# A change to a kernel

A Trainium2 kernel in Tile for eight cores. Each change is traced through the code before it is run; then its result is given, and at the end why.

## The inputs

From the reference program:

~~~python
D_MODEL = 2048
BATCH = 1
SEQ = 256
DEPTH = 1
HEAD_DIM = 64
N_MIXERS = 4
GROUP_WIDTH = D_MODEL // N_MIXERS
N_HEADS = GROUP_WIDTH // HEAD_DIM
NSA_KV_HEADS = 2
NSA_GQA = N_HEADS // NSA_KV_HEADS
CMP_LEN = 32
CMP_STRIDE = 16
SLC_LEN = 64
SLC_TOP = 16
WINDOW = 512
FORCE_BONUS = 1.0e3
N_BUCKETS = 32
MAX_DISTANCE = 1024
CONV_W = 3
CHUNK = 128
Q_BLOCK = 128
D_FF = -(-8 * D_MODEL // (3 * 256)) * 256
NEG_INF = -1.0e30
A_Q_COLS = N_HEADS * HEAD_DIM
A_KV_COLS = 6 * NSA_KV_HEADS * HEAD_DIM
A_GATE_COLS = 3 * N_HEADS
B_COLS = 3 * GROUP_WIDTH
C_COLS = 2 * GROUP_WIDTH
D_COLS = 3 * GROUP_WIDTH
SPLIT_POINTS = (A_Q_COLS, A_Q_COLS + A_KV_COLS, A_Q_COLS + A_KV_COLS + A_GATE_COLS, A_Q_COLS + A_KV_COLS + A_GATE_COLS + B_COLS, A_Q_COLS + A_KV_COLS + A_GATE_COLS + B_COLS + C_COLS)
W_IN_COLS = SPLIT_POINTS[-1] + D_COLS
kernel_name = 'hybrid_nsa_conv_sgu_stickbreak'
_drawn_inputs = setup_float32
def setup_float32(seed: int = 0) -> dict:
    key = jax.random.key(0)
    ks = jax.random.split(key, 18)
    f32 = jnp.float32
    def nrm(k, shape, scale):
        return jax.random.normal(k, shape, f32) * scale
    res_scale = (2 * DEPTH) ** -0.5
    return {
        'x': nrm(ks[0], (BATCH, SEQ, D_MODEL), 1.0),
        'w_in': nrm(ks[1], (DEPTH, D_MODEL, W_IN_COLS), D_MODEL ** -0.5),
        'w_out': nrm(ks[2], (DEPTH, D_MODEL, D_MODEL), D_MODEL ** -0.5 * res_scale),
        'norm_mix': 1.0 + nrm(ks[3], (DEPTH, D_MODEL), 0.05),
        'norm_ffn': 1.0 + nrm(ks[4], (DEPTH, D_MODEL), 0.05),
        'q_gain': 1.0 + nrm(ks[5], (DEPTH, HEAD_DIM), 0.05),
        'k_gain': 1.0 + nrm(ks[6], (DEPTH, HEAD_DIM), 0.05),
        'cmp_pos': nrm(ks[7], (DEPTH, 2, CMP_LEN, HEAD_DIM), 0.1),
        'cmp_w1': nrm(ks[8], (DEPTH, 2, CMP_LEN * HEAD_DIM, HEAD_DIM), (CMP_LEN * HEAD_DIM) ** -0.5),
        'cmp_w2': nrm(ks[9], (DEPTH, 2, HEAD_DIM, HEAD_DIM), HEAD_DIM ** -0.5),
        'rel_table': nrm(ks[10], (N_BUCKETS, N_HEADS), 0.5),
        'conv_w': nrm(ks[11], (DEPTH, CONV_W, GROUP_WIDTH), CONV_W ** -0.5),
        'sgu_w': nrm(ks[12], (DEPTH, N_HEADS, CHUNK, CHUNK), CHUNK ** -0.5),
        'sgu_b': 1.0 + nrm(ks[13], (DEPTH, N_HEADS, CHUNK), 0.1),
        'group_gain': 1.0 + nrm(ks[14], (DEPTH, D_MODEL), 0.05),
        'w_ffn_gate': nrm(ks[15], (DEPTH, D_MODEL, D_FF), D_MODEL ** -0.5),
        'w_ffn_up': nrm(ks[16], (DEPTH, D_MODEL, D_FF), D_MODEL ** -0.5),
        'w_ffn_down': nrm(ks[17], (DEPTH, D_FF, D_MODEL), D_FF ** -0.5 * res_scale),
    }
def setup_float32(seed=0):
    import zlib
    import numpy as np
    out = dict(_drawn_inputs(seed))
    spreads = {}
    factors = {'q_gain': 5.058, 'k_gain': 4.855}
    for name, (base, spread) in spreads.items():
        noise = np.random.default_rng([zlib.crc32(name.encode()), seed]).standard_normal(out[name].shape)
        drawn = base * np.exp(spread * noise) if base else spread * noise
        out[name] = __import__('jax').numpy.asarray(drawn.astype(out[name].dtype))
    for name, factor in factors.items():
        out[name] = (out[name] * factor).astype(out[name].dtype)
    return out
def setup_inputs():
    return {k: jnp.asarray(v).astype(jnp.bfloat16) for k, v in setup_float32(0).items()}
~~~

## The kernel

This version passes the check below. Parts that the changes do not touch are left out, as marked.

~~~python
import math
import numpy as np
import ml_dtypes
import concourse.bass as bass
from concourse import mybir
F32 = mybir.dt.float32
BF = mybir.dt.bfloat16
ACT = mybir.ActivationFunctionType
ALU = mybir.AluOpType
# ... lines 10 to 16 stand in the diff
    return {
        "w_out": (None, None, SH),
        "w_ffn_gate": (None, None, SH),
# ... lines 20 to 31 left out
def kernel(tc, ins, outs):
    nc = tc.nc
    V, S, G, P = nc.vector, nc.scalar, nc.gpsimd, nc.tensor
    consts = np.zeros((128, 512), np.float32)
# ... lines 36 to 40 left out
    onehot = np.zeros((33, 384), np.float32)
# ... lines 42 to 52 left out
    with (
        tc.sbuf_pool(name="wt", bufs=1) as wp,
        tc.sbuf_pool(name="sb", bufs=1) as sp,
        tc.psum_pool(name="ps", bufs=1) as pp_,
    ):
        pid_s = nc.sync.partition_id()
        pid_g = nc.gpsimd.partition_id()
        pid_v = nc.vector.partition_id()
        def T(shape, dt, name):
            return sp.tile(shape, dt, name=name)
# ... lines 63 to 71 stand in the diff
        cst = T([128, 512], BF, "cst")
        nc.sync.dma_start(out=cst[:, 0:128], in_=consts[:, 0:128])
        ident, dmask, triu = cst[:, 0:128], cst[:, 128:384], cst[:, 384:512]
        rows0 = T([16, 128], BF, "rows0")
        nc.sync.dma_start(out=rows0[:], in_=ins["norm_mix"][0].rearrange("(c p) -> c p", p=128))
        xt = [wp.tile([128, 2048], BF, name=f"xt{h}", tag=f"xt{h}") for h in range(2)]
        junk = wp.tile([128, 2048], BF, name="junk", tag="junk")
        wA = wp.tile([128, 16, 163], BF, name="wA")
        wB = wp.tile([128, 16, 512], BF, name="wB", tag="wB")
        for j in range(2):
            nc.sync.dma_start(out=xt[0][:, 1024 * j : 1024 * j + 1024], in_=x_d[0:128, 1024 * j : 1024 * j + 1024])
        for q in range(4):
            sl = slice(4 * q, 4 * q + 4)
            nc.sync.dma_start(out=wB[:, sl, :], in_=win[:, sl, bass.ds(pid_s * 512 + 1304, 512)])
            nc.sync.dma_start(out=wA[:, sl, :], in_=win[:, sl, bass.ds(pid_s * 163, 163)])
            if q == 0:
                nc.sync.dma_start(out=xt[1][:], in_=x_d[128:256, :])
        rows = T([32, 128], BF, "rows")
        G.memset(rows[:], 0.0)
        tabc = T([33, 1], BF, "tabc")
        G.memset(tabc[:], 1.0)
        mhalf = T([128, 8], F32, "mhalf")
        G.memset(mhalf[:], -0.5)
        G.dma_start(out=tabc[0:32, :], in_=ins["rel_table"][:, :])
        oh = T([33, 384], BF, "oh")
        G.dma_start(out=oh[:], in_=onehot[:, :])
        G.dma_start(out=rows[0:2, :], in_=ins["norm_ffn"][0].rearrange("(c p) -> c p", p=128)[bass.ds(pid_g * 2, 2), :])
        G.dma_start(out=rows[2:6, 0:64], in_=ins["group_gain"][0].rearrange("(m c) -> m c", m=4)[:, bass.ds(pid_g * 64, 64)])
        G.dma_start(out=rows[6:9, 0:64], in_=ins["conv_w"][0])
        qkg = T([128, 2, 64], BF, "qkg")
        G.dma_start(out=qkg[:, 0, :], in_=ins["q_gain"][0:1, :].to_broadcast([128, 64]))
        G.dma_start(out=qkg[:, 1, :], in_=ins["k_gain"][0:1, :].to_broadcast([128, 64]))
        pos = T([32, 128], BF, "pos")
        G.dma_start(out=pos[:].rearrange("l (i d) -> l i d", i=2), in_=ins["cmp_pos"][0].rearrange("i l d -> l i d"))
        w2 = T([128, 128], BF, "w2")
        sguw = T([128, 128], BF, "sguw")
# ... lines 108 to 114 stand in the diff
        G.dma_start(out=sguw[:], in_=ins["sgu_w"][0, 0])
        G.dma_start(out=cst[:, 128:512], in_=consts[:, 128:512])
        G.dma_start(out=sgub[:], in_=ins["sgu_b"][0])
        G.memset(ones[:], 1.0)
        tmask = T([128, 1], F32, "tmask")
        gps = PSB([128, 48], BF, "gps")
        P.transpose(gps[:, 0:16], rows0[:], ident[0:16, 0:16])
        gmix = T([128, 16], F32, "gmix")
        V.tensor_copy(gmix[:], gps[:, 0:16])
        def rsqrt(out, in_, scale, eps):
            n = in_.shape[-1]
            tmp = sp.tile([in_.shape[0], n], F32, name="rs_tmp", tag=f"rs{n}_{in_.shape[0]}", bufs=3)
            G.tensor_scalar(tmp[:], in_, scale, eps, ALU.mult, ALU.add)
            G.tensor_tensor(out=out, in0=tmp[:], in1=mhalf[0 : in_.shape[0], 0:n], op=ALU.pow)
        xT = [T([128, 16, 128], BF, f"xT{h}") for h in range(2)]
        rstd = [T([128, 1], F32, f"rstd{h}") for h in range(2)]
        ssx = [T([128, 1], F32, f"ssx{h}") for h in range(2)]
        def xpose(h):
            for b in range(4):
                tp = PSB([128, 4, 128], BF, "xtp")
                for c in range(4):
                    P.transpose(tp[:, c, :], xt[h][:, (4 * b + c) * 128 : (4 * b + c + 1) * 128], ident)
                for c in range(4):
                    k = 4 * b + c
                    if c % 2 == 0:
                        V.tensor_scalar(xT[h][:, k, :], tp[:, c, :], gmix[:, k : k + 1], None, ALU.mult)
                    else:
                        S.activation(xT[h][:, k, :], tp[:, c, :], ACT.Copy, scale=gmix[:, k : k + 1])
        accs = []
        def stage1(h, q):
            accB, accA = accs[h]
# ... lines 146 to 172 stand in the diff
                    mybir.DependencyInfo(mybir.DependencyClass.Sync, mybir.DependencyReason.DATA),
                    reason="keep few bulk loads in flight",
                )
            chain.append(d)
        for i in range(2):
            bulk(
# ... lines 179 to 181 left out
        W = T([128, 256], BF, "W")
        nc.sync.dma_start(out=W[:], in_=toep[127 : 127 + 383 * 128].rearrange("(p f) -> p f", p=128)[:, 0:256])
        wo = wp.tile([128, 4, 4, 256], BF, name="wo")
# ... lines 185 to 191 left out
        rsqrt(rstd[0][:], ssx[0][:], 1.0 / 2048, 1e-6)
        rsqrt(rstd[1][:], ssx[1][:], 1.0 / 2048, 1e-6)
# ... lines 194 to 200 left out
        rM = [T([128, 4, 512], BF, f"rM{h}") for h in range(2)]
# ... lines 202 to 205 left out
        sX = [T([128, 256], BF, f"sX{h}") for h in range(2)]
        sS = [T([128, 1], F32, f"sS{h}") for h in range(2)]
        rS = [T([128, 8, 1], F32, f"rS{h}") for h in range(2)]
        rX = [T([128, 8, 256], BF, f"rX{h}") for h in range(2)]
        sH = [T([128, 6, 128], BF, f"sH{h}") for h in range(2)]
        rHa = [T([128, 8, 384], BF, f"rHa{h}") for h in range(2)]
        rHb = [T([128, 8, 256], BF, f"rHb{h}") for h in range(2)]
        rHc = [T([128, 4, 128], BF, f"rHc{h}") for h in range(2)]
# ... lines 214 to 220 stand in the diff
                inc = 0
                for dst, src, kind, pat, kw in pairs:
                    inc += cc.remote_dma_broadcast_einops(dst, src, remote_sem=sem, **{kind: pat}, **kw)
                cc.wait_inc(sem, inc, acquire=[p[0] for p in pairs])
            AGP = "R p f -> S p R f"
            stage1(1, 0)
            for q in range(1, 4):
                for h in range(2):
                    stage1(h, q)
                if q == 2:
                    gp2 = PSB([128, 48], BF, "gp2")
                    P.transpose(gp2[:, 0:32], rows[:], ident[0:32, 0:32])
                    pst = PSB([128, 32], BF, "pst")
                    P.transpose(pst[:], pos[:], ident[0:32, 0:32])
                    sgt = PSB([128, 128], BF, "sgt")
                    P.transpose(sgt[:], sguw[:], ident)
            for h in range(2):
                S.activation(sB[h][:], accs[h][0][:], ACT.Copy, scale=rstd[h][:])
                V.tensor_scalar(sA[h][:], accs[h][1][:, 0:163], rstd[h][:], None, ALU.mult)
                xchg([
                    (rA[h][:], sA[h][:], "repeat", AGP, {}),
                    (rB[h][:], sB[h][:].rearrange("p (s c) -> p s c", s=8), "rearrange", "R p S c -> S p R c", {}),
                ])
            def mark(i):
# ... lines 245 to 251 stand in the diff
            wd_b = wp.tile([128, 8, 256], BF, name="wd_b", tag="xt0")
            wd_c = wp.tile([128, 4, 256], BF, name="wd_c", tag="junk")
            dsrc = ins["w_ffn_down"][0].rearrange("(r k) n -> r k n", r=8)
            def loads():
                seq = [(wo[:, m : m + 2].rearrange("p m a n -> p m (a n)"), wo_src[:, m : m + 2], 1.6, None) for m in (0, 2)]
                for tg, tu_, lo, n, d, tag in ((wga, wua, 0, 384, 1.2, "wa"), (wgb, wub, 384, 320, 1.0, "wb")):
                    for q in range(4):
                        sl = slice(4 * q, 4 * q + 4)
                        seq.append((tg[:, sl, :], gsrc[:, sl, lo : lo + n], d, None))
                        seq.append((tu_[:, sl, :], usrc[:, sl, lo : lo + n], d, tag if q == 3 else None))
                for r in range(8):
                    seq.append((wd_a[:, 4 * r : 4 * r + 4, :], dsrc[r, 0:512, :].rearrange("(c p) n -> p c n", p=128), 0.8, None))
                seq.append((wd_b[:], dsrc[:, 512:640, :].rearrange("r p n -> p r n"), 1.6, None))
                seq.append((
# ... lines 266 to 268 left out
                after = m1
                for i, (o, src, d, tag) in enumerate(seq):
                    if i == GATE1:
                        yield "wait", "mark1"
                        after = gates[0]
                    if i == GATE2:
# ... lines 275 to 281 stand in the diff
                    if tag:
                        yield "set", tag, 2.0
            gates = [None, None]
            done = {}
            def drive(chains, lat=0.16):
                free, live = {}, []
                for prio, t, gen in chains:
                    live.append([prio, t, gen, next(gen)])
                while live:
                    best = None
                    for c in live:
                        step = c[3]
                        if step[0] == "wait":
                            if step[1] not in done:
# ... lines 296 to 302 stand in the diff
                    step = c[3]
                    if step[0] == "wait":
                        c[1] = start
# ... lines 306 to 313 stand in the diff
            gv = T([128, 32], F32, "gv")
            gffn, ggain, cw = gv[:, 0:2], gv[0:64, 2:6], gv[0:64, 6:9]
            gq = T([128, 64], F32, "gq")
            sguT = T([128, 128], BF, "sguT")
            posT = T([32 * 4, 32], BF, "posT")
            pbt = T([128, 2], BF, "pbt")
            prow = T([1, 2, 128], BF, "prow")
            def consts1():
                yield "V", 0.1
                V.tensor_copy(gv[:], gp2[:, 0:32])
                yield "V", 0.2
                V.tensor_tensor(out=gq[:], in0=qkg[:, 0, :], in1=qkg[:, 1, :], op=ALU.mult)
                V.tensor_scalar(gq[:], gq[:], 0.125, None, ALU.mult)
                yield "set", "gq", 0
                yield "V", 0.1
                V.tensor_copy(posT[:], pst[:])
                yield "V", 0.2
                V.tensor_tensor(out=sguT[:], in0=sgt[:], in1=triu, op=ALU.mult)
                yield "set", "sguT", 0
                yield "V", 0.1
                V.tensor_scalar(w2[:], w2[:], 0.5, None, ALU.mult)
                yield "P", 0.9
                pb = PSB([128, 1], F32, "pb")
# ... lines 337 to 342 left out
                pbr = PSB([1, 2, 128], BF, "pbr")
                for j in range(2):
                    P.transpose(pbr[:, j, :], pbt[:, j : j + 1], ident)
                yield "V", 0.2
                V.tensor_copy(prow[:], pbr[:])
                yield "set", "prow", 0
            kvs = [T([128, 7, 64], BF, f"kvs{h}") for h in range(2)]
            qT = [T([64, 128], BF, f"qT{h}") for h in range(2)]
            ksT = T([64, 2, 256], BF, "ksT")
            dkT = T([64, 256], BF, "dkT")
            zT = T([64, 258], F32, "zT")
            V.memset(zT[:, 0:2], 0.0)
            cvT = T([128, 256], BF, "cvT")
            kcT = T([64, 16], BF, "kcT")
            vcn = [T([16, 64], BF, f"vcn{h}") for h in range(2)]
            guv = [T([128, 128], BF, f"guv{h}") for h in range(2)]
            uT = [T([64, 128], BF, f"uT{h}") for h in range(2)]
            bT = [T([64, 5, 128], BF, f"bT{h}") for h in range(2)]
            sqm = [T([64, 4, 128], BF, f"sqm{h}") for h in range(2)]
            rAf = [rA[h][:].rearrange("p r c -> p (r c)") for h in range(2)]
            def gelu2(out, x, shape, name):
                t = sp.tile(shape, F32, name=name + "_t", tag=f"gel{shape[1] // 100}", bufs=2)
                tt = t[:, 0 : x.shape[-1]]
                yield "S", 0.2
                S.activation(tt, x, ACT.Square, scale=0.044715 ** 0.5)
                yield "V", 0.2
                V.scalar_tensor_tensor(out=tt, in0=tt, scalar=1.0, in1=x, op0=ALU.add, op1=ALU.mult)
                yield "S", 0.2
                S.activation(tt, tt, ACT.Tanh, scale=0.7978845608028654)
                yield "V", 0.2
                V.scalar_tensor_tensor(out=out, in0=tt, scalar=1.0, in1=x, op0=ALU.add, op1=ALU.mult)
            def mix_c(h):
# ... lines 375 to 377 left out
                S.activation(vj[:], guv[h][:, 64:128], ACT.Copy, scale=1.0 / 512, accum_out=sC[h][:, 0:1])
                yield "S", 0.25
                S.activation(vj[:], guv[h][:, 64:128], ACT.Square, scale=512 ** -0.5, accum_out=sC[h][:, 1:2])
                yield "G", 0.1
                xchg([(rC[h][:], sC[h][:], "repeat", AGP, {})])
                yield "set", f"x2{h}", 2.0
                yield "P", 0.1
                tu = PSB([64, 128], BF, "tu")
                P.transpose(tu[:], guv[h][:, 0:64], ident)
                yield "V", 0.15
                V.tensor_scalar(uT[h][:], tu[:], 0.5, None, ALU.mult)
                yield "wait", f"x2{h}"
                cs = T([128, 2], F32, f"cst{h}")
                yield "V", 0.1
                V.tensor_reduce(out=cs[:], in_=rC[h][:].rearrange("p r j -> p j r"), axis=AX.X, op=ALU.add)
                var = T([128, 1], F32, f"var{h}")
                yield "V", 0.1
                V.scalar_tensor_tensor(out=var[:], in0=cs[:, 0:1], scalar=cs[:, 0:1], in1=cs[:, 1:2], op0=ALU.mult, op1=ALU.subtract)
# ... lines 396 to 400 left out
                V.tensor_scalar(vn[:], guv[h][:, 64:128], cs[:, 0:1], vr[:], ALU.subtract, ALU.mult)
                yield "wait", "sguT"
# ... lines 403 to 414 left out
            def mix_k(h):
# ... lines 416 to 427 left out
                nc_ = n0 + nb
                yield "wait", "cv0"
                yield "P", 0.9
                cp = PSB([128, 8], F32, "cp")
                for l in range(32):
                    t0 = 16 * n0 + l
                    P.matmul(cp[:, 0:nb], lhsT=w1[:, l, :], rhs=cvT[:, t0 : t0 + 16 * (nb - 1) + 1 : 16], start=l == 0, stop=False)
                yield "wait", "prow"
# ... lines 436 to 441 left out
                cq = PSB([8, 128], F32, "cq")
# ... lines 443 to 446 left out
                S.activation(kj[0:nb, :], cq[0:nb, 0:64], ACT.Square, accum_out=kss[0:nb, :])
# ... lines 448 to 454 left out
                V.tensor_scalar(kcn[0:nb, :], cq[0:nb, 0:64], kr[0:nb, :], None, ALU.mult)
                yield "P", 0.05
                tkc = PSB([64, 8], BF, "tkc")
                P.transpose(tkc[:, 0:nb], kcn[0:nb, :], ident[0:nb, 0:nb])
                yield "V", 0.1
                V.tensor_copy(kcT[:, n0:nc_], tkc[:, 0:nb])
                yield "set", f"k{h}", 0
            def mix_a(h):
                nk, nkb = 128 * (h + 1), h + 1
                nc_ = 7 if h == 0 else 15
                yield "V", 0.2
                V.tensor_copy(
                    kvs[h][:, 2:6, :],
                    rAf[h][:, 768:1280].rearrange("p (i c) -> p i c", i=4)[:, :, bass.ds((pid_v // 4) * 64, 64)],
                )
                yield "V", 0.1
                V.tensor_copy(kvs[h][:, 6, :], rAf[h][:, bass.ds(pid_v * 64, 64)])
                qk = kvs[h][:, 2:7:2, :]
                sq3 = T([128, 3, 64], F32, f"sq3{h}")
                yield "V", 0.25
                V.tensor_tensor(out=sq3[:], in0=qk, in1=qk, op=ALU.mult)
                ss3 = T([128, 3], F32, f"ss3{h}")
                yield "V", 0.25
                V.tensor_reduce(out=ss3[:], in_=sq3[:], axis=AX.X, op=ALU.add)
                r3 = T([128, 3], F32, f"r3{h}")
                yield "G", 1.1
# ... lines 481 to 496 stand in the diff
                yield "wait", "ks0"
                yield "P", 0.5
                sc = PSB([128, 2, 256], F32, "sc")
                for i in range(2):
                    P.matmul(sc[:, i, 0:nk], lhsT=qT[h][:], rhs=ksT[:, i, 0:nk], start=True, stop=False)
                    P.matmul(sc[:, i, 0:nk], lhsT=ident, rhs=W[:, 256 - nk : 256], start=False, stop=True)
                nm = T([128, 3], F32, f"nm{h}")
                yield "V", 0.4
                V.tensor_reduce(out=nm[:, 1:3], in_=sc[:, :, 0:nk], axis=AX.X, op=ALU.max, negate=True)
                ls = T([128, 3], F32, f"ls{h}")
                pr = T([128, 2, nk], BF, f"pr{h}")
# ... lines 508 to 524 stand in the diff
                V.tensor_tensor(out=wl[:, 1:3], in0=wl[:, 1:3], in1=gt[:, 1:3], op=ALU.mult)
                yield "V", 0.35
                for i in range(2):
                    V.tensor_scalar(pr[:, i, :], pr[:, i, :], wl[:, 1 + i : 2 + i], None, ALU.mult)
                yield "P", 0.25 * nkb
                tp = PSB([128, 2, 2, 128], BF, "tp")
                for i in range(2):
                    for b in range(nkb):
                        P.transpose(tp[:, i, b, :], pr[:, i, 128 * b : 128 * b + 128], ident)
# ... lines 534 to 567 stand in the diff
                    for b in range(nkb):
                        P.matmul(oa[:], lhsT=kvs[b][:, 3 + 2 * i, :], rhs=pT[:, i, b, :], start=i == 0 and b == 0, stop=False)
                for b in range(nkb):
                    n = 7 if b == 0 else 8
                    P.matmul(oa[:], lhsT=vcn[b][0:n, :], rhs=pcs[0:n, b, :], start=False, stop=b == nkb - 1)
                yield "S", 0.2
                S.activation(sqm[h][:, 0, :], oa[:], ACT.Square)
                yield "V", 0.2
                V.tensor_scalar(sM[h][:, 0, :], oa[:], ggain[:, 0:1], None, ALU.mult)
                yield "P", 0.1
                qs = PSB([128, 1], F32, "qs")
# ... lines 579 to 582 left out
                xchg([
                    (rM[h][:, :, 0:128], sM[h][:, 0, :], "repeat", "R (l a) f -> S (R l) a f", {"sizes": {"l": 16}}),
                    (rQa[h][:], sQa[h][:], "repeat", AGP, {}),
                ])
                if h == 0:
# ... lines 588 to 593 stand in the diff
                tb = PSB([64, 5, 128], BF, "tb")
                for j, src in enumerate((0, 1, 2, 5, 6)):
                    P.transpose(tb[:, j, :], rB[h][:, src, :], ident)
# ... lines 597 to 599 left out
                S.copy(bT[h][:, 0:4, :], tb[:, 0:4, :])
                yield "set", f"b{h}", 0
                yield "wait", "b0"
                yield "P", 0.5
                zd = PSB([128, 512], F32, "zd")
                P.matmul(zd[:, 0:nk], lhsT=bT[h][:, 3, :], rhs=dkT[:, 0:nk], start=True, stop=False)
                P.matmul(zd[:, 0:nk], lhsT=ident, rhs=dmask[:, 256 - nk : 256], start=False, stop=True)
                om = T([128, nk], F32, f"om{h}")
                yield "S", 0.25
                S.activation(om[:], zd[:, 0:nk], ACT.Tanh, scale=0.0625)
                yield "V", 0.2
                V.tensor_scalar(om[:], om[:], -0.5, 0.5, ALU.mult, ALU.add)
                Fp = T([128, nk + 1], F32, f"Fp{h}")
# ... lines 613 to 619 stand in the diff
                yield "P", 0.1 * nkb
                ta = PSB([128, 2, 128], BF, "ta")
                for b in range(nkb):
                    P.transpose(ta[:, b, :], ad[:, 128 * b : 128 * b + 128], ident)
                aT = T([128, nkb, 128], BF, f"aT{h}")
                yield "S", 0.25
                S.copy(aT[:], ta[:, 0:nkb, :])
                yield "P", 0.1 * nkb
                od = PSB([64, 128], F32, "od")
                for b in range(nkb):
                    P.matmul(od[:], lhsT=rB[b][:, 7, :], rhs=aT[:, b, :], start=b == 0, stop=b == nkb - 1)
                yield "V", 0.2
                V.tensor_scalar(sM[h][:, 3, :], od[:], ggain[:, 3:4], None, ALU.mult)
                yield "S", 0.2
                S.activation(sqm[h][:, 3, :], od[:], ACT.Square)
                yield "set", f"d{h}", 0
            def mix_b(h):
                t0 = 2 + 128 * h
                yield "wait", f"b{h}"
                yield "G", 0.3
                G.tensor_tensor(out=zT[:, t0 : t0 + 128], in0=bT[h][:, 1, :], in1=bT[h][:, 2, :], op=ALU.mult)
# ... lines 641 to 654 stand in the diff
                V.tensor_scalar(sM[h][:, 1, :], y[:], ggain[:, 1:2], None, ALU.mult)
                yield "set", f"bb{h}", 0
            def mix_q(h):
                yield "wait", f"bb{h}"
                yield "wait", f"c{h}"
                yield "wait", f"d{h}"
                yield "P", 0.1
                qs = PSB([128, 3], F32, "qs3")
# ... lines 663 to 667 left out
                xchg([
                    (rM[h][:, :, 128:512], sM[h][:, 1:4, :].rearrange("p m t -> p (m t)"), "repeat", "R (l a) f -> S (R l) a f", {"sizes": {"l": 16}}),
                    (rQb[h][:], sQb[h][:], "repeat", AGP, {}),
# ... lines 671 to 716 stand in the diff
                rf = T([128, 1], F32, f"rf{h}")
                for piece, (n, wg, wu) in enumerate(((384, wga, wua), (320, wgb, wub))):
                    yield "wait", "w" + "ab"[piece]
                    for k in range(16):
                        yield "P", 2 * n / 1950 - 0.2
                        if k == 0:
                            ga = PSB([128, 512], F32, "ga")
                            ua = PSB([128, 512], F32, "ua")
                        lh = rX[h][:, k // 2, 128 * (k % 2) : 128 * (k % 2) + 128]
# ... lines 726 to 731 stand in the diff
                        rsqrt(rf[:], sf[:], 1.0 / 2048, 1e-6)
                    yield "set", f"f{h}{piece}", 0
                    fin[h][piece] = (ga, ua, rf)
            fin = [[None, None], [None, None]]
            def ffn_out(h, piece):
                yield "wait", f"f{h}{piece}"
                n = (384, 320)[piece]
                ga, ua, rf = fin[h][piece]
                sg = sp.tile([128, 384], BF, name="sg", tag="sg", bufs=2)
                yield "S", 0.5
                S.activation(sg[:, 0:n], ga[:, 0:n], ACT.Silu, scale=rf[:])
                hid = sp.tile([128, 384], BF, name="hid", tag="hid", bufs=2)
                yield "V", 0.5
                V.scalar_tensor_tensor(out=hid[:, 0:n], in0=ua[:, 0:n], scalar=rf[:], in1=sg[:, 0:n], op0=ALU.mult, op1=ALU.mult)
                yield "P", 0.25
                th = PSB([128, 3, 128], BF, "th")
                if piece == 0:
                    for j in range(3):
                        P.transpose(th[:, j, :], hid[:, 128 * j : 128 * j + 128], ident)
# ... lines 751 to 753 left out
                    xchg([(rHa[h][:], sH[h][:, 0:3, :].rearrange("p a t -> p (a t)"), "repeat", AGP, {})])
                    yield "set", f"x5a{h}", 4.0
                else:
                    for j in range(2):
                        P.transpose(th[:, j, :], hid[:, 128 * j : 128 * j + 128], ident)
                    P.transpose(th[0:64, 2, :], hid[:, 256:320], ident)
# ... lines 760 to 763 left out
                    xchg([
                        (rHb[h][:], sH[h][:, 3:5, :].rearrange("p a t -> p (a t)"), "repeat", AGP, {}),
                        (rHc[h][:], sH[h][0:64, 5, :], "repeat", "R (l a) f -> S (R l) a f", {"sizes": {"l": 16}}),
                    ])
                    yield "set", f"x5b{h}", 3.5
            def down(h):
                ops = [("a", rHa[h][:, r, 128 * j : 128 * j + 128], wd_a[:, 4 * r + j, :]) for r in range(8) for j in range(3)]
                for r in range(8):
                    for j in range(2):
                        ops.append(("b", rHb[h][:, r, 128 * j : 128 * j + 128], wd_a[:, 4 * r + 3, :] if j == 0 else wd_b[:, r, :]))
                for a in range(4):
                    ops.append(("b", rHc[h][:, a, :], wd_c[:, a, :]))
                yield "wait", "wd"
                for i in range(0, 44, 4):
                    yield "wait", f"x5{ops[i][0]}{h}"
                    yield "P", 0.33
                    if i == 0:
                        acc = PSB([128, 256], F32, "accd")
                    for j in range(i, i + 4):
                        P.matmul(acc[:], lhsT=ops[j][1], rhs=ops[j][2], start=j == 0, stop=j == 43)
                yield "V", 0.4
                V.tensor_tensor(out=sO[h][:], in0=acc[:], in1=x1[h][:], op=ALU.add)
                yield "G", 0.2
                xchg([(rO[h][:], sO[h][:], "repeat", AGP, {})])
                nc.sync.dma_start(out=outs[0][0, 128 * h : 128 * h + 128, :], in_=rO[h][:].rearrange("p r c -> p (r c)"))
            chains = [(0.0, 19.0, consts1()), (0.0, 20.5, loads())]
            for h, t in ((0, 21.3), (1, 22.8)):
                d = 0.5 * h
# ... lines 792 to 797 stand in the diff
        sched.__exit__(None, None, None)
~~~

## The check

Each version is built for the chip and then run in the instruction-level simulator with its race detector on. The run must end, and the outputs must be finite and agree with the reference within bounds. A version can fail by a data race, a semaphore race, a deadlock, NaN or inf, wrong values, a read of memory that it has not written, or a refusal by the build. The simulator fills memory that was never written with NaN and refuses most reads of bytes that still belong to an earlier tile. Tile gives a tile its slot at its first write; tiles of one tag take their slots in the order in which the code first writes them, while other ready work may be reordered; a deadlock over slots is found when the kernel is built.

## Change 1, to the kernel above

~~~diff
--- before.py
+++ after.py
@@ -10,7 +10,7 @@
 AX = mybir.AxisListType
 GROUPS = [list(range(8))]
 NEG = -1.0e30
-GATE1, GATE2 = 9, 12
+GATE1, GATE2 = 7, 10
 DEPTH = 2
 SH = ("core_a", "core_b", "hbm")
 def input_shard_spec():
@@ -63,9 +63,16 @@
         def PS(shape, dt, name, tag, bufs):
             return pp_.tile(shape, dt, name=name, tag=tag, bufs=bufs)
         def PSB(shape, dt, name):
-            return pp_.tile(shape, dt, name=name, tag="ps", bufs=8)
+            return pp_.tile(shape, dt, name=name, tag="ps", bufs=7)
         sched = tc.manual_schedule()
         sched.__enter__()
+        wz = T([128, 512], BF, "wz")
+        V.memset(wz[:], 0.0)
+        wps = pp_.tile([128, 512], F32, name="wps", tag="wps", bufs=1)
+        def warm(n):
+            for _ in range(n):
+                P.matmul(wps[:], lhsT=wz[:, 0:128], rhs=wz[:], start=True, stop=True)
+        warm(7)
         w1 = wp.tile([128, 32, 128], BF, name="w1")
         V.memset(w1[0:64, :, 64:128], 0.0)
         V.memset(w1[64:128, :, 0:64], 0.0)
@@ -108,7 +115,6 @@
         sgub = T([1, 128], BF, "sgub")
         xown = T([128, 2, 256], BF, "xown")
         ones = T([128, 128], BF, "ones")
-        zeros = T([128, 256], F32, "zeros")
         G.memset(w2[:], 0.0)
         for i in range(2):
             G.dma_start(out=w2[64 * i : 64 * i + 64, 64 * i : 64 * i + 64], in_=ins["cmp_w2"][0, i])
@@ -146,27 +152,27 @@
             for k in range(4 * q, 4 * q + 4):
                 P.matmul(accB[:], lhsT=xT[h][:, k, :], rhs=wB[:, k, :], start=k == 0, stop=k == 15)
                 P.matmul(accA[:, 0:163], lhsT=xT[h][:, k, :], rhs=wA[:, k, :], start=k == 0, stop=k == 15)
+        tab = T([33, 128], BF, "tab")
+        V.tensor_copy(tab[:], tabc[:].to_broadcast([33, 128]))
         xpose(0)
         for h in range(2):
             accs.append((PSB([128, 512], F32, "accB"), PSB([128, 512], F32, "accA")))
         stage1(0, 0)
-        xpose(1)
-        for h in range(2):
-            S.activation(junk[:], xt[h][:], ACT.Square, accum_out=ssx[h][:])
-        tab = T([33, 128], BF, "tab")
-        V.tensor_copy(tab[:], tabc[:].to_broadcast([33, 128]))
         rps = PSB([128, 512], F32, "rps")
         P.matmul(rps[:, 0:384], lhsT=tab[:], rhs=oh[:], start=True, stop=True)
         rsb = T([128, 384], BF, "rsb")
         V.tensor_copy(rsb[:], rps[:, 0:384])
         nc.sync.dma_start(out=toep[:].rearrange("(p f) -> p f", p=128), in_=rsb[:])
+        xpose(1)
+        for h in range(2):
+            S.activation(junk[:], xt[h][:], ACT.Square, accum_out=ssx[h][:])
         chain = []
         marks = T([1, 8], F32, "marks")
-        def bulk(out, in_, after=None):
+        def bulk(out, in_, after=None, depth=DEPTH):
             d = nc.sync.dma_start(out=out, in_=in_)
             deps = [after] if after is not None else []
-            if len(chain) >= DEPTH:
-                deps.append(chain[-DEPTH])
+            if len(chain) >= depth:
+                deps.append(chain[-depth])
             for i in deps:
                 tc.add_manual_dep(
                     d.ins, i.ins.name,
@@ -214,7 +220,7 @@
         sO = [T([128, 256], BF, f"sO{h}") for h in range(2)]
         rO = [T([128, 8, 256], BF, f"rO{h}") for h in range(2)]
         shared = [t[:] for h in range(2) for t in (rA[h], rB[h], rC[h], rM[h], rQa[h], rQb[h], rX[h], rS[h], rHa[h], rHb[h], rHc[h], rO[h])]
-        with tc.collective(replica_groups=GROUPS, shared_outs=shared, sems=16) as cc:
+        with tc.collective(replica_groups=GROUPS, shared_outs=shared, sems=18) as cc:
             sems = list(cc.sems)
             def xchg(pairs):
                 sem = sems.pop(0)
@@ -245,7 +251,6 @@
                 return G.memset(marks[0:1, i : i + 1], 0.0)
             m1 = mark(0)
             G.dma_start(out=xown[:], in_=x_d.rearrange("(h p) d -> p h d", p=128)[:, :, bass.ds(pid_g * 256, 256)])
-            G.memset(zeros[:], 0.0)
             G.memset(tmask[:], 1.0)
             G.affine_select(out=tmask[:], in_=tmask[:], pattern=[[0, 1]], compare_op=ALU.is_ge, fill=0.0, base=-31, channel_multiplier=1)
             wd_a = wp.tile([128, 32, 256], BF, name="wd_a", tag="wB")
@@ -275,7 +280,7 @@
                         yield "wait", "mark2"
                         after = gates[1]
                     yield "D", d - 0.1
-                    bulk(o, src, after)
+                    bulk(o, src, after, DEPTH + (i > GATE2))
                     after = None
                     if i == 1:
                         yield "set", "wo", 2.0
@@ -296,7 +301,7 @@
                                 continue
                             start = max(c[1], done[step[1]])
                         else:
-                            start = max(c[1], free.get(step[0], 0.0))
+                            start = max(c[1] + (step[2] if len(step) > 2 else 0.0), free.get(step[0], 0.0))
                         if best is None or start + c[0] < best[0]:
                             best = (start + c[0], start, c)
                     _, start, c = best
@@ -306,8 +311,10 @@
                     elif step[0] == "set":
                         done[step[1]] = c[1] + step[2]
                     else:
+                        if step[0] == "P" and free.get("P", 0) > 0:
+                            warm(int((start - free["P"] - 0.05) / 0.27))
                         free[step[0]] = start + step[1]
-                        c[1] = start + step[1] + lat
+                        c[1] = max(start + step[1] + lat, c[1])
                     c[3] = next(c[2], None)
                     if c[3] is None:
                         live.remove(c)
@@ -481,16 +488,18 @@
                 rsqrt(r3[:], ss3[:], 1.0 / 64, 1e-6)
                 qkn = T([128, 3, 64], BF, f"qkn{h}")
                 yield "wait", "gq"
-                yield "V", 0.5
+                yield "S", 0.15
+                S.activation(qkn[:, 0, :], kvs[h][:, 2, :], ACT.Copy, scale=r3[:, 0:1])
+                yield "V", 0.35, -0.3
                 V.scalar_tensor_tensor(out=qkn[:, 2, :], in0=kvs[h][:, 6, :], scalar=r3[:, 2:3], in1=gq[:], op0=ALU.mult, op1=ALU.mult)
-                for i in range(2):
-                    V.tensor_scalar(qkn[:, i, :], kvs[h][:, 2 + 2 * i, :], r3[:, i : i + 1], None, ALU.mult)
+                V.tensor_scalar(qkn[:, 1, :], kvs[h][:, 4, :], r3[:, 1:2], None, ALU.mult)
                 yield "P", 0.3
                 tq = PSB([64, 3, 128], BF, "tq")
                 for i in range(3):
                     P.transpose(tq[:, i, :], qkn[:, i, :], ident)
                 yield "V", 0.15
                 V.tensor_copy(qT[h][:], tq[:, 2, :])
+                yield "set", f"q{h}", 0
                 yield "V", 0.2
                 V.tensor_copy(ksT[:, :, 128 * h : 128 * h + 128], tq[:, 0:2, :])
                 yield "set", f"ks{h}", 0
@@ -508,17 +517,8 @@
                 for i in range(2):
                     yield "S", 0.35
                     S.activation(pr[:, i, :], sc[:, i, 0:nk], ACT.Exp, bias=nm[:, 1 + i : 2 + i], accum_out=ls[:, 1 + i : 2 + i])
-                gt = T([128, 3], F32, f"gt{h}")
-                yield "V", 0.1
-                V.tensor_copy(gt[:], rAf[h][:, bass.ds(pid_v * 3 + 1280, 3)])
-                yield "S", 0.1
-                S.activation(gt[:], gt[:], ACT.Tanh, scale=0.5)
-                yield "V", 0.1
-                V.tensor_scalar(gt[:], gt[:], 0.5, 0.5, ALU.mult, ALU.add)
-                if h == 0:
-                    yield "V", 0.1
-                    V.tensor_tensor(out=gt[:, 0:1], in0=gt[:, 0:1], in1=tmask[:], op=ALU.mult)
-                wl = T([128, 3], F32, f"wl{h}")
+                yield "wait", f"g{h}"
+                wl, gt = wls[h], gts[h]
                 yield "V", 0.1
                 V.reciprocal(wl[:, 1:3], ls[:, 1:3])
                 yield "V", 0.1
@@ -534,34 +534,8 @@
                 pT = T([128, 2, nkb, 128], BF, f"pT{h}")
                 yield "S", 0.4
                 S.copy(pT[:], tp[:, :, 0:nkb, :])
-                yield "wait", f"k{h}"
-                yield "wait", "k0"
-                yield "P", 0.2
-                scc = PSB([128, 16], F32, "scc")
-                c0 = 159 if h == 0 else 31
-                P.matmul(scc[:, 0:nc_], lhsT=qT[h][:], rhs=kcT[:, 0:nc_], start=True, stop=False)
-                P.matmul(scc[:, 0:nc_], lhsT=ident, rhs=W[:, c0 : c0 + 16 * (nc_ - 1) + 1 : 16], start=False, stop=True)
-                yield "V", 0.1
-                V.tensor_reduce(out=nm[:, 0:1], in_=scc[:, 0:nc_], axis=AX.X, op=ALU.max, negate=True)
-                prc = T([128, 16], BF, f"prc{h}")
-                yield "S", 0.25
-                S.activation(prc[:, 0:nc_], scc[:, 0:nc_], ACT.Exp, bias=nm[:, 0:1], accum_out=ls[:, 0:1])
-                yield "V", 0.1
-                V.reciprocal(wl[:, 0:1], ls[:, 0:1])
-                yield "V", 0.1
-                V.tensor_tensor(out=wl[:, 0:1], in0=wl[:, 0:1], in1=gt[:, 0:1], op=ALU.mult)
-                yield "V", 0.15
-                V.tensor_scalar(prc[:, 0:nc_], prc[:, 0:nc_], wl[:, 0:1], None, ALU.mult)
-                yield "P", 0.2 * nkb
-                tpc = PSB([16, 2, 128], BF, "tpc")
-                for b in range(nkb):
-                    n = 7 if b == 0 else 8
-                    P.transpose(tpc[0:n, b, :], prc[:, 7 * b : 7 * b + n], ident)
-                pcs = T([16, 2, 128], BF, f"pcT{h}")
-                yield "V", 0.15 * nkb
-                for b in range(nkb):
-                    n = 7 if b == 0 else 8
-                    V.tensor_copy(pcs[0:n, b, :], tpc[0:n, b, :])
+                pcs = pcss[h]
+                yield "wait", f"s{h}"
                 yield "P", 0.3 * nkb
                 oa = PSB([64, 128], F32, "oa")
                 for i in range(2):
@@ -588,6 +562,59 @@
                     gates[0] = mark(1)
                     yield "set", "mark1", 0
                 yield "set", f"x3a{h}", 2.3
+            gts = [T([128, 3], F32, f"gt{h}") for h in range(2)]
+            wls = [T([128, 3], F32, f"wl{h}") for h in range(2)]
+            pcss = [T([16, 2, 128], BF, f"pcT{h}") for h in range(2)]
+            def mix_g(h):
+                gt = gts[h]
+                yield "V", 0.1
+                V.tensor_copy(gt[:], rAf[h][:, bass.ds(pid_v * 3 + 1280, 3)])
+                yield "S", 0.1
+                S.activation(gt[:], gt[:], ACT.Tanh, scale=0.5)
+                yield "V", 0.1
+                V.tensor_scalar(gt[:], gt[:], 0.5, 0.5, ALU.mult, ALU.add)
+                if h == 0:
+                    yield "V", 0.1
+                    V.tensor_tensor(out=gt[:, 0:1], in0=gt[:, 0:1], in1=tmask[:], op=ALU.mult)
+                yield "set", f"g{h}", 0
+            def mix_s(h):
+                nk, nkb = 128 * (h + 1), h + 1
+                nc_ = 7 if h == 0 else 15
+                gt = gts[h]
+                nmc = T([128, 1], F32, f"nmc{h}")
+                lsc = T([128, 1], F32, f"lsc{h}")
+                wlc = T([128, 1], F32, f"wlc{h}")
+                yield "wait", f"k{h}"
+                yield "wait", "k0"
+                yield "wait", f"q{h}"
+                yield "P", 0.2
+                scc = PSB([128, 16], F32, "scc")
+                c0 = 159 if h == 0 else 31
+                P.matmul(scc[:, 0:nc_], lhsT=qT[h][:], rhs=kcT[:, 0:nc_], start=True, stop=False)
+                P.matmul(scc[:, 0:nc_], lhsT=ident, rhs=W[:, c0 : c0 + 16 * (nc_ - 1) + 1 : 16], start=False, stop=True)
+                yield "V", 0.1
+                V.tensor_reduce(out=nmc[:], in_=scc[:, 0:nc_], axis=AX.X, op=ALU.max, negate=True)
+                yield "wait", f"g{h}"
+                prc = T([128, 16], BF, f"prc{h}")
+                yield "S", 0.25
+                S.activation(prc[:, 0:nc_], scc[:, 0:nc_], ACT.Exp, bias=nmc[:], accum_out=lsc[:])
+                yield "V", 0.1
+                V.reciprocal(wlc[:], lsc[:])
+                yield "V", 0.1
+                V.tensor_tensor(out=wlc[:], in0=wlc[:], in1=gt[:, 0:1], op=ALU.mult)
+                yield "V", 0.15
+                V.tensor_scalar(prc[:, 0:nc_], prc[:, 0:nc_], wlc[:], None, ALU.mult)
+                yield "P", 0.2 * nkb
+                tpc = PSB([16, 2, 128], BF, "tpc")
+                for b in range(nkb):
+                    n = 7 if b == 0 else 8
+                    P.transpose(tpc[0:n, b, :], prc[:, 7 * b : 7 * b + n], ident)
+                pcs = pcss[h]
+                yield "V", 0.15 * nkb
+                for b in range(nkb):
+                    n = 7 if b == 0 else 8
+                    V.tensor_copy(pcs[0:n, b, :], tpc[0:n, b, :])
+                yield "set", f"s{h}", 0
             def mix_d(h):
                 nk, nkb = 128 * (h + 1), h + 1
                 yield "P", 0.5
@@ -613,7 +640,7 @@
                 yield "G", 0.1
                 G.memset(Fp[:, nk : nk + 1], 1.0)
                 yield "V", 0.5
-                V.tensor_tensor_scan(out=Fp[:, 0:nk][:, ::-1], data0=om[:, ::-1], data1=zeros[:, 0:nk], initial=1.0, op0=ALU.mult, op1=ALU.add)
+                V.tensor_tensor_scan(out=Fp[:, 0:nk][:, ::-1], data0=om[:, ::-1], data1=wz[:, 0:nk], initial=1.0, op0=ALU.mult, op1=ALU.add)
                 ad = T([128, nk], BF, f"ad{h}")
                 yield "V", 0.3
                 V.tensor_tensor(out=ad[:], in0=Fp[:, 1 : nk + 1], in1=Fp[:, 0:nk], op=ALU.subtract)
@@ -641,14 +668,14 @@
                 yield "set", f"z{h}", 0
                 yield "wait", "z0"
                 y = T([64, 128], F32, f"y{h}")
-                yield "V", 0.2
-                V.tensor_scalar(y[:], zT[:, t0 - 2 : t0 + 126], cw[:, 0:1], None, ALU.mult)
-                yield "V", 0.25
-                V.scalar_tensor_tensor(out=y[:], in0=zT[:, t0 - 1 : t0 + 127], scalar=cw[:, 1:2], in1=y[:], op0=ALU.mult, op1=ALU.add)
-                yield "V", 0.25
-                V.scalar_tensor_tensor(out=y[:], in0=zT[:, t0 : t0 + 128], scalar=cw[:, 2:3], in1=y[:], op0=ALU.mult, op1=ALU.add)
-                yield "V", 0.2
-                V.tensor_tensor(out=y[:], in0=y[:], in1=bT[h][:, 0, :], op=ALU.mult)
+                yield "G", 0.4
+                G.tensor_scalar(y[:], zT[:, t0 - 2 : t0 + 126], cw[:, 0:1], None, ALU.mult)
+                yield "G", 0.4
+                G.scalar_tensor_tensor(out=y[:], in0=zT[:, t0 - 1 : t0 + 127], scalar=cw[:, 1:2], in1=y[:], op0=ALU.mult, op1=ALU.add)
+                yield "G", 0.4
+                G.scalar_tensor_tensor(out=y[:], in0=zT[:, t0 : t0 + 128], scalar=cw[:, 2:3], in1=y[:], op0=ALU.mult, op1=ALU.add)
+                yield "G", 0.4
+                G.tensor_tensor(out=y[:], in0=y[:], in1=bT[h][:, 0, :], op=ALU.mult)
                 yield "S", 0.2
                 S.activation(sqm[h][:, 1, :], y[:], ACT.Square)
                 yield "V", 0.2
@@ -671,46 +698,61 @@
                 ])
                 yield "set", f"x3b{h}", 3.2
             x1 = [T([128, 256], F32, f"x1{h}") for h in range(2)]
+            accw = [[None] * 4 for h in range(2)]
+            def wout_mm(h, part):
+                yield "wait", "wo"
+                yield "wait", f"x3{part}{h}"
+                for m in ((1, 2, 3) if part == "b" else (0,)):
+                    yield "P", 0.55
+                    acc = PSB([128, 256], F32, "acco")
+                    for a in range(4):
+                        P.matmul(acc[:], lhsT=rM[h][:, a, 128 * m : 128 * m + 128], rhs=wo[:, m, a, :], start=a == 0, stop=a == 3)
+                    accw[h][m] = acc
+                    yield "set", f"w{h}{m}", 0
             def wout(h):
                 rms = T([128, 4], F32, f"rms{h}")
                 rg = T([128, 4], F32, f"rg{h}")
+                xb = T([128, 256], BF, f"xb{h}")
                 prev = xown[:, h, :]
-                yield "wait", "wo"
                 for part, ms in (("b", (1, 2, 3)), ("a", (0,))):
                     rQ = rQb[h] if part == "b" else rQa[h]
                     lo, hi = ms[0], ms[-1] + 1
                     yield "wait", f"x3{part}{h}"
                     yield "V", 0.1
                     V.tensor_reduce(out=rms[:, lo:hi], in_=rQ[:].rearrange("p r m -> p m r"), axis=AX.X, op=ALU.add)
-                    yield "G", 0.2 + 0.3 * len(ms)
+                    yield "G", 0.4 + 0.2 * len(ms)
                     rsqrt(rg[:, lo:hi], rms[:, lo:hi], 1.0 / 512, 1e-6)
                     for m in ms:
-                        yield "P", 0.5
-                        acc = PSB([128, 256], F32, "acco")
-                        for a in range(4):
-                            P.matmul(acc[:], lhsT=rM[h][:, a, 128 * m : 128 * m + 128], rhs=wo[:, m, a, :], start=a == 0, stop=a == 3)
-                        yield "V", 0.35
-                        V.scalar_tensor_tensor(out=x1[h][:], in0=acc[:], scalar=rg[:, m : m + 1], in1=prev, op0=ALU.mult, op1=ALU.add)
+                        yield "wait", f"w{h}{m}"
+                        if m == 0:
+                            yield "V", 0.4
+                            V.scalar_tensor_tensor(out=xb[:], in0=accw[h][m][:], scalar=rg[:, m : m + 1], in1=prev, op0=ALU.mult, op1=ALU.add)
+                        yield "V", 0.4, (-0.16 if m == 0 else 0.0)
+                        V.scalar_tensor_tensor(out=x1[h][:], in0=accw[h][m][:], scalar=rg[:, m : m + 1], in1=prev, op0=ALU.mult, op1=ALU.add)
                         prev = x1[h][:]
-                xb = T([128, 256], BF, f"xb{h}")
-                yield "V", 0.15
-                V.tensor_copy(xb[:], x1[h][:])
-                xj = sp.tile([128, 256], BF, name="xj", tag="xj", bufs=1)
-                yield "S", 0.4
-                S.activation(xj[:], x1[h][:], ACT.Square, accum_out=sS[h][:])
-                yield "P", 0.2
+                yield "set", f"x1{h}", 0
+                yield "P", 0.2, -0.4
                 tx = PSB([128, 2, 128], BF, "tx")
                 for j in range(2):
                     P.transpose(tx[:, j, :], xb[:, 128 * j : 128 * j + 128], ident)
-                yield "V", 0.4
-                for j in range(2):
-                    V.tensor_scalar(sX[h][:, 128 * j : 128 * j + 128], tx[:, j, :], gffn[:, j : j + 1], None, ALU.mult)
+                yield "S", 0.25
+                S.activation(sX[h][:, 128:256], tx[:, 1, :], ACT.Copy, scale=gffn[:, 1:2])
+                yield "V", 0.2, -0.4
+                V.tensor_scalar(sX[h][:, 0:128], tx[:, 0, :], gffn[:, 0:1], None, ALU.mult)
                 yield "G", 0.2
-                xchg([(rX[h][:], sX[h][:], "repeat", AGP, {}), (rS[h][:], sS[h][:], "repeat", AGP, {})])
+                xchg([(rX[h][:], sX[h][:], "repeat", AGP, {})])
                 if h == 0:
                     gates[1] = mark(2)
                     yield "set", "mark2", 0
                 yield "set", f"x4{h}", 3.2
+            def wout_s(h):
+                yield "wait", f"x1{h}"
+                xj = sp.tile([128, 256], BF, name="xj", tag="xj", bufs=1)
+                yield "S", 0.4
+                S.activation(xj[:], x1[h][:], ACT.Square, accum_out=sS[h][:])
+                yield "G", 0.1
+                xchg([(rS[h][:], sS[h][:], "repeat", AGP, {})])
+                yield "set", f"xs{h}", 2.0
             def gate_up(h):
                 yield "wait", f"x4{h}"
                 sf = T([128, 1], F32, f"sf{h}")
@@ -726,6 +768,7 @@
                         P.matmul(ga[:, 0:n], lhsT=lh, rhs=wg[:, k, :], start=k == 0, stop=k == 15)
                         P.matmul(ua[:, 0:n], lhsT=lh, rhs=wu[:, k, :], start=k == 0, stop=k == 15)
                     if piece == 0:
+                        yield "wait", f"xs{h}"
                         yield "V", 0.1
                         V.tensor_reduce(out=sf[:], in_=rS[h][:].rearrange("p r o -> p (r o)"), axis=AX.X, op=ALU.add)
                         yield "G", 0.7
@@ -792,6 +835,7 @@
                 chains += [
                     (0.0 + d, t, mix_k(h)), (0.0 + d, t, mix_a(h)), (0.1 + d, t + 0.3, mix_c(h)), (0.1 + d, t + 0.3, mix_d(h)),
                     (0.3 + d, t, mix_b(h)), (0.0 + d, t, mix_q(h)), (0.0 + d, t, wout(h)),
+                    (0.0 + d, t, mix_g(h)), (0.0 + d, t, mix_s(h)), (0.0 + d, t, wout_mm(h, "a")), (0.1 + d, t, wout_mm(h, "b")), (0.3 + d, t, wout_s(h)),
                     (1.0 + d, t, gate_up(h)), (0.7 + d, t, ffn_out(h, 0)), (0.7 + d, t, ffn_out(h, 1)), (2.0 + d, t, down(h)),
                 ]
             drive(chains)
~~~

### Trace

1. Hunks in order.
 - GATE1/GATE2 become 7/10.
 - Tag "ps" goes from 8 to 7 bufs; new `wz` [128,512] BF, `wps` (tag "wps", one bank) and `warm(n)`.
 - `zeros` is removed; `tab` and the `rps` block move earlier.
 - `bulk` takes `depth`.
 - `sems=18`.
 - `drive` reads a third field and calls `warm`.
 - `mix_a`: `qkn[:,0,:]` on S, `set q`; gates move to `mix_g`, the compressed branch to `mix_s`.
 - The scan reads `wz`.
 - `mix_b`: four ops move to G.
 - `wout` splits into `wout_mm`, `wout`, `wout_s`; `gate_up` waits `xs`.

2. PSUM total: 7 "ps" banks plus one for `wps` is 8. "ps" with 8 filled PSUM before, so no other bank was in use. `wps` is [128,512] F32, 2 KiB, one bank. Its matmuls read `wz`, written by `V.memset(wz[:], 0.0)` first. It is never read, and all its writers are TensorE with one full row tile, so they write in issue order. Closed.

3. Do 7 slots last through the prologue? `gps` is freed by the `gmix` copy. `xpose(0)` writes four `xtp` tiles, each read by V and S. `accs` takes 4 slots at `stage1`, or at `stage1(1,0)` for h=1. `rps` is one, read into `rsb`; `xpose(1)` rotates the rest. After q==2, `gp2`, `pst`, `sgt` are written: 4+3 = 7, exactly the pool. No new "ps" tile is written before `sB[h]`/`sA[h]` evacuate the accumulators, and those evacuations need only `stage1` and `rstd`. Closed, with no slack.

4. Moved `tab`/`rps`: `tabc` is filled by `G.memset` and the `rel_table` DMA, `oh` by its DMA, both issued above. `toep` is still stored before `W` loads from it. Nothing in the block reads `xT[1]` or `ssx`. Closed.

5. `drive`. A "wait" is judged before the third field is used. A "set" step has three fields, so `c[1] + step[2]` now delays when a set such as `("set", "x20", 2.0)` is chosen. Does that break an order? The set stores `done = c[1] + step[2]` with `c[1]` untouched, and waiters stay blocked until it is chosen. Only emission order moves. Negative fields such as -0.4 move the modelled start, but a generator's instructions still follow its own order, so `P.transpose(tx...)` is emitted after the V write of `xb`. `warm` with a negative count runs zero times. Closed.

6. Can every wait be met? `best` would be None if all chains waited.
 - `g{h}`: `mix_g` has no waits.
 - `q{h}`: set in `mix_a` after `gq`, before its wait on `s{h}`.
 - `s{h}`: `mix_s` needs k, k0, q, g; none needs s.
 - `w{h}{m}`: `wout_mm` needs "wo" and x3 only.
 - `x1{h}` by `wout`, `xs{h}` by `wout_s`.
 - Loads: "wo" at i=1; mark1 at i=7, from `mix_a(0)`, which needs no gate/up weight; mark2 at i=10, from `wout(0)`, which needs "wo" only. "wa" is set at i=9 (items 2..9), "wb" at i=17.
 Closed.

7. Semaphores: calls to `xchg` are 2 in the prologue, then per h: mix_c, mix_a, mix_q, wout, ffn_out twice, down, making 2+14 = 16. `wout_s` adds 2: 18, the new `sems`. Each exchange pops its own semaphore. `rX` and `rS` now have separate ones; `rS` is read after `yield "wait", f"xs{h}"`, after its `wait_inc` with acquire. Closed.

8. Bulk depth: at i=11 the dependency becomes `chain[-3]`, when the chain is longer than 3. These are pacing edges; Tile's data edges remain for the reused tags "wB", "xt0", "junk". Closed.

9. Moved reads. `gts`, `wls`, `pcss` are bound before `drive` runs any generator. `wl[:,1:3]` is written by the reciprocal before the multiply; column 0 has no reader left. `nmc`, `lsc`, `wlc` are each written before being read. `pcs[0:n,b,:]` is written for n=7 (b=0) and 8 (b=1), exactly what `oa` reads. `vcn[b]` was covered by k{h}, k0; `s{h}` follows both waits. `tmask` is written by G before the chains. Closed.

10. `qkn`: S handles i=0 from `kvs[h][:,2,:]` with `r3[:,0:1]`; V handles i=1 from index 4 with `r3[:,1:2]`, and index 2 as before. Same values. Closed.

11. `xb` at m=0: it reads `accw[h][0]` and `prev` = `x1[h]` after m=1,2,3, before the next op updates `x1` in place; same expression, rounded to BF. The old copy gave the same value. Closed.

12. `tx` is one bank read by S (j=1) and V (j=0). Could the two collide? The Trainium skill's PSUM page says two different engines on one bank and quadrant raise PSUM_COLLISION, reads included. Tile tracks bank overlap within a tensor and serializes such pairs, and `xpose` alternates V and S on `tp` under the same tracking. Closed.

13. `mix_b` on G: `zT`, `y`, `cw` (a slice of `gv`), `bT` are all SBUF; no PSUM operand, which the skill's PSUM page forbids to GpSimd. Each G op reads the previous `y` on the same 64 partitions, and Tile orders it. The skill does not say whether `scalar_tensor_tensor` exists on GpSimd; no printed line refuses it. A small doubt stays open.

14. Scan: `data1=wz[:,0:nk]`, nk ≤ 256 of 512, zeros in BF with `om` F32; the skill has the engine converting streams to fp32. `wz` takes 1024 bytes as `zeros` did (256×4); six [128,1] tiles add little.

15. Slot pressure later. `wout_mm` can hold 3 banks (b) plus 1 (a) per h, 8 for both against 7. Would that be a cycle? The readers are V ops needing `rg` from G and remote `rQ`, not later matmuls of that chain; h=1 starts 1.5 later with priority +0.5, and h=0's readers follow its exchange by about 1.5 to 3 units. `ga`/`ua` for h=0 come 3.2 after `wout(0)`; with four h=1 tiles that is 6. The mixer chains mostly hold a single tile each. The exact emission order rests on left-out lines; no cycle is shown.

16. Weighing: semaphores, waits, first writes and values all close. The riskiest new access is the early `acco` allocation in `wout_mm` under 7 slots, where no cycle is shown. Second is the G `scalar_tensor_tensor`. The forecast is a pass, with a residual chance of a slot deadlock.

Verdict before the run: it passes the check (chance of passing: 75 in 100).

### Result

The version was refused by the build.

~~~text
ValueError: I-697: Engine Pool is invalid for TensorScalarPtr instruction. Must be DVE. A scalar_tensor_tensor runs only on the Vector engine (DVE), and the compiler refuses the program. Use nc.vector.scalar_tensor_tensor
~~~

## Trying a fix

The build refuses a TensorScalarPtr instruction on engine Pool and names the operation: `scalar_tensor_tensor`, which must be on DVE. Change 1 moved the two middle steps of `mix_b` to `G.scalar_tensor_tensor`, one with `cw[:, 1:2]` and one with `cw[:, 2:3]`; step 13 left exactly this open as a small doubt. Having every operand in SBUF does not make the operation legal on that engine. Each of these two taps needs its `scalar_tensor_tensor` on an engine that has it. Moving only these two back to `V` supplies that without a new buffer. The multiply by `cw[:, 0:1]` and the final product are other operations and stay on `G`. The other printed `scalar_tensor_tensor` calls already use `V`.

~~~diff
--- before.py
+++ after.py
@@ -671,8 +671,8 @@
                 yield "G", 0.4
                 G.tensor_scalar(y[:], zT[:, t0 - 2 : t0 + 126], cw[:, 0:1], None, ALU.mult)
-                yield "G", 0.4
-                G.scalar_tensor_tensor(out=y[:], in0=zT[:, t0 - 1 : t0 + 127], scalar=cw[:, 1:2], in1=y[:], op0=ALU.mult, op1=ALU.add)
-                yield "G", 0.4
-                G.scalar_tensor_tensor(out=y[:], in0=zT[:, t0 : t0 + 128], scalar=cw[:, 2:3], in1=y[:], op0=ALU.mult, op1=ALU.add)
+                yield "V", 0.25
+                V.scalar_tensor_tensor(out=y[:], in0=zT[:, t0 - 1 : t0 + 127], scalar=cw[:, 1:2], in1=y[:], op0=ALU.mult, op1=ALU.add)
+                yield "V", 0.25
+                V.scalar_tensor_tensor(out=y[:], in0=zT[:, t0 : t0 + 128], scalar=cw[:, 2:3], in1=y[:], op0=ALU.mult, op1=ALU.add)
                 yield "G", 0.4
                 G.tensor_tensor(out=y[:], in0=y[:], in1=bT[h][:, 0, :], op=ALU.mult)
~~~

Both refused calls become the Vector calls that passed before the change, and Tile orders `y` between the two engines. No tile, bank or semaphore is added. Two risks remain: `G.tensor_scalar` with the pointer scalar `cw[:, 0:1]` might meet the same engine rule, although the message names only `scalar_tensor_tensor`, and the refusal may have hidden a deadlock over the 7 "ps" slots. A pass is more likely. Chance of passing: 72 in 100.

The patched version passed the check.

The run confirms that the build takes both calls on `V` and that the moved `G.tensor_scalar` with `cw[:, 0:1]` is accepted; it was not run on a chip. The forecast's "Both refused calls" goes too far: the message reports one refusal and does not say which. The patch cures the fault and gives up half of the move to GpSimd; two of the four operations stay on `G`.

## Why change 1 failed

The deciding rule joins engine and opcode: a `scalar_tensor_tensor` belongs to the Vector engine alone, whatever its shapes, dtypes, memory or order. It comes from the build's message. Before the change both calls were on `V`, which protected them. The passing run bears this out, since `tensor_scalar` with a pointer scalar and `tensor_tensor` stay on `G` and are accepted.

On a chip. The build refuses this version, so no program exists and nothing reaches a chip.

The trace in hindsight. Step 13 went wrong. It reached the right lines, wrote "no printed line refuses it" and left "a small doubt", which step 16 ranked second under a forecast of a pass. It checked memory (no PSUM operand) and order, but let the opcode's legality on GpSimd pass because nothing printed forbade it. It also says that each G op reads the previous `y`; the first reads only `zT` and `cw`, which is harmless.

The printed code offered a hint, not proof: every other `scalar_tensor_tensor` printed is on `V`, while GpSimd is printed with `G.tensor_scalar` and `G.tensor_tensor` inside `rsqrt`. Two of the moved calls thus had a passing precedent by name on that engine (the `tensor_scalar` in `rsqrt` takes immediates, the moved one takes `cw[:, 0:1]`), and the two `scalar_tensor_tensor` calls had none.

The count in step 3 holds: 4 accumulators and `gp2`, `pst`, `sgt` make 7, and the `rps` and `xtp` tiles of the same tag are released earlier. Step 8 has a harmless slip: `if len(chain) >= depth` takes `chain[-3]` from a length of 3, not only above it, and at i=11 the chain is longer anyway. Step 15 left the slot question unresolved; the patched version keeps that `wout_mm` structure with 7 slots and passes.

To carry over. When a change moves an instruction to another engine, check that the engine takes that opcode, apart from whether it can reach the memory; a `scalar_tensor_tensor` is refused on GpSimd, and a form with no precedent there in passing code deserves a heavy doubt.
